# A change to a kernel

A Trainium2 kernel in raw Bass. Each change is traced through the code before it is run; then its result is given, and at the end why.

## The inputs

From the reference program:

~~~python
D_MODEL = 1024
BATCH = 1
SEQ = 256
DEPTH = 2
GRID_W = 64
CTX_LEN = 256
MLA_HEADS = 8
MLA_NOPE = 64
MLA_ROPE = 32
MLA_V = 64
MLA_Q_LORA = 256
MLA_KV_LORA = 128
MLA_SCALE = (MLA_NOPE + MLA_ROPE) ** -0.5
NA_HEADS = 4
NA_HEAD_DIM = 64
NA_WIN_R = 8
NA_WIN_C = 16
NA_COL_BLOCK = 16
NA_KEY_COLS = 32
NA_SCALE = NA_HEAD_DIM ** -0.5
FT_GROUPS = 4
FT_GROUP_DIM = 64
N_EXPERTS = 16
N_GROUPS = 4
EXPERTS_PER_GROUP = N_EXPERTS // N_GROUPS
TOP_K = 2
EXPERT_FF = 256
ROPE_THETA = 10000.0
NORM_EPS = 1e-6
Q_BLOCK = 128
NEG_INF = -1e30
N_BRANCH = 3
MLA_WIDTH = MLA_HEADS * MLA_V
NA_WIDTH = NA_HEADS * NA_HEAD_DIM
FT_WIDTH = FT_GROUPS * FT_GROUP_DIM
IN_SPLITS = (MLA_Q_LORA, MLA_KV_LORA, MLA_ROPE, NA_WIDTH, NA_WIDTH, NA_WIDTH, FT_WIDTH)
IN_WIDTH = sum(IN_SPLITS)
kernel_name = 'hybrid_mla_natten_fnet_groupmoe_block'
_drawn_inputs = setup_inputs
def setup_inputs(seed: int = 0) -> dict:
    key = jax.random.key(seed)
    ks = jax.random.split(key, 32)
    cnt = [0]
    def nrm(shape, scale):
        k = ks[cnt[0]]
        cnt[0] += 1
        return jax.random.normal(k, shape, jnp.float32) * scale
    D = D_MODEL
    L = DEPTH
    return {
        'x': nrm((BATCH, SEQ, D), 1.0),
        'c': nrm((BATCH, D), 1.0),
        'ctx': nrm((BATCH, CTX_LEN, D), 1.0),
        'c_ctx': nrm((D,), 1.0),
        'w_ada': nrm((L, D, 6 * D), 0.5 * D ** -0.5),
        'b_ada': nrm((L, 6 * D), 0.02),
        'norm1_g': 1.0 + nrm((L, D), 0.05),
        'norm2_g': 1.0 + nrm((L, D), 0.05),
        'w_in': nrm((L, D, IN_WIDTH), D ** -0.5),
        'q_norm_g': 1.0 + nrm((L, MLA_Q_LORA), 0.05),
        'w_q_up': nrm((L, MLA_Q_LORA, MLA_HEADS * (MLA_NOPE + MLA_ROPE)), MLA_Q_LORA ** -0.5),
        'kv_norm_g': 1.0 + nrm((L, MLA_KV_LORA), 0.05),
        'w_kv_up': nrm((L, MLA_KV_LORA, MLA_HEADS * (MLA_NOPE + MLA_V)), MLA_KV_LORA ** -0.5),
        'na_rpb': nrm((L, NA_HEADS, 2 * NA_WIN_R - 1, 2 * NA_WIN_C - 1), 0.1),
        'w_gate': nrm((L, D, N_BRANCH * D), D ** -0.5),
        'b_gate': nrm((L, N_BRANCH * D), 0.02),
        'w_br_mla': nrm((L, MLA_WIDTH, D), MLA_WIDTH ** -0.5),
        'w_br_na': nrm((L, NA_WIDTH, D), NA_WIDTH ** -0.5),
        'w_br_ft': nrm((L, FT_WIDTH, D), FT_WIDTH ** -0.5),
        'w_out': nrm((L, D, D), D ** -0.5),
        'router_w': nrm((D, N_EXPERTS), D ** -0.5),
        'router_bias': nrm((N_EXPERTS,), 0.01),
        'w_e_gate': nrm((L, N_EXPERTS, D, EXPERT_FF), D ** -0.5),
        'w_e_up': nrm((L, N_EXPERTS, D, EXPERT_FF), D ** -0.5),
        'w_e_down': nrm((L, N_EXPERTS, EXPERT_FF, D), EXPERT_FF ** -0.5),
        'final_norm_g': 1.0 + nrm((D,), 0.05),
    }
def setup_inputs(seed=0):
    import zlib
    import numpy as np
    out = dict(_drawn_inputs(seed))
    spreads = {}
    factors = {'q_norm_g': 6.754, 'kv_norm_g': 8.0, 'na_rpb': 8.0, 'b_gate': 5.925}
    for name, (base, spread) in spreads.items():
        noise = np.random.default_rng([zlib.crc32(name.encode()), seed]).standard_normal(out[name].shape)
        drawn = base * np.exp(spread * noise) if base else spread * noise
        out[name] = jnp.asarray(drawn.astype(out[name].dtype))
    for name, factor in factors.items():
        out[name] = (out[name] * factor).astype(out[name].dtype)
    return out
~~~

## The kernel

This version passes the check below. Parts that the changes do not touch are left out, as marked.

~~~python
from contextlib import ExitStack
import concourse.bass as bass
from concourse import mybir
import numpy as np
F32 = mybir.dt.float32
F32R = mybir.dt.float32r
ALU = mybir.AluOpType
ACT = mybir.ActivationFunctionType
AX = mybir.AxisListType.X
P = 128
D = 1024
KB = D // P
S_LAT = 256
S_CTX = 256
T = S_LAT + S_CTX
DEPTH = 2
# ... lines 17 to 29 left out
MOD = 6 * KB
CH = 2048
# ... lines 32 to 37 left out
RAW = 5
HALF = CH // 2
# ... lines 40 to 49 left out
def build(nc, wts, xin, vecs, rope, dft, biases, out):
    ctx = ExitStack()
    with ctx:
        base = nc.sbuf_base + (-nc.sbuf_base) % 64
        at = [base]
        def place(name, shape, dt, off=None):
            size = 4 * int(np.prod(shape[1:]))
            o = at[0] if off is None else off
            if off is None:
                at[0] += size + (-size) % 32
            return nc.alloc_sbuf_tensor_at(name, shape, dt, offset=o)
        x = place("x", [P, KB, T], F32)
        h_at = at[0]
        h_hi = place("h_hi", [P, KB, T], F32R)
        h_lo = place("h_lo", [P, KB, T], F32R)
        xc = nc.alloc_sbuf_tensor_at("xc", [P, KB, T], F32, offset=h_at)
        raw = place("raw", [P, RAW, CH], F32)
        raw_at = at[0] - 4 * RAW * CH
        lo = place("lo", [P, RAW, CH], F32R, raw_at)
# ... lines 69 to 78 left out
        mod = place("mod", [P, DEPTH, MOD, 2], F32)
# ... lines 80 to 85 left out
        before = place("before", [P, P], F32)
# ... lines 87 to 90 left out
        A0 = at[0]
        K1 = 1024
# ... lines 93 to 119 left out
        htok_hi = place("htok_hi", [P, 4, D], F32R, A0 + 16 * K1)
        htok_lo = place("htok_lo", [P, 4, D], F32R, A0 + 32 * K1)
        hu = place("hu", [P, 5, D], F32, A0 + 4 * K1)
        yring = place("yring", [P, 2, D], F32, A0 + 24 * K1)
        yt = place("yt", [P, 4, D], F32, A0 + 4 * K1)
# ... lines 125 to 132 stand in the diff
        zeros = place("zeros", [P, D], F32, A0 + 64 * K1)
        rt = place("rt", [P, 14, 4, N_EXP], F32, R0)
        shw = place("shw", [P, 2, KB, N_EXP], F32, R0)
        pairs6 = place("pairs6", [P, 4, 4, 8], F32, R0 + 2 * 256)
        wins = place("wins", [P, 4, 4, 8], F32, R0 + 4 * 256)
# ... lines 138 to 165 left out
        by_slot = nc.dram_tensor("by_slot", [7 * P, D], F32).ap()
        gates_by_slot = nc.dram_tensor("gates_by_slot", [7 * P, 4], F32).ap()
        y_by_slot = [nc.dram_tensor(f"y_by_slot{l}", [(6 - 2 * l) * P + 1, D], F32).ap() for l in range(DEPTH)]
        shift_by_stream = nc.dram_tensor("shift_by_stream", [2, D], F32).ap()
        bank = [ctx.enter_context(nc.psum_tensor(f"bank{i}", [P, 512], F32)) for i in range(8)]
        def sem(name):
# ... lines 172 to 178 stand in the diff
        x_in = [sem(f"x_in{a}") for a in range(4)]
        ada_used = sem("ada_used")
        ada_rows = sem("ada_rows")
        ada_turned = sem("ada_turned")
        ada_mod = sem("ada_mod")
        cst_in = [sem(f"cst_in{l}") for l in range(DEPTH)]
        nab_in = [sem(f"nab_in{l}") for l in range(DEPTH)]
# ... lines 186 to 204 left out
        hrows_put = sem("hrows_put")
        hu_in = [sem("hu_in0"), sem("hu_in1")]
# ... lines 207 to 210 left out
        gshi_done = sem("gshi_done")
        gxhi_done = sem("gxhi_done")
# ... lines 213 to 253 left out
        w_used = sem("w_used")
# ... lines 255 to 262 left out
        def results(n, banks=None, chunk=False):
            got = []
# ... lines 265 to 275 left out
        def items(l):
            got = []
# ... lines 278 to 290 left out
        plan = []
        for l in range(DEPTH):
# ... lines 293 to 331 left out
            n_unit = 4 + n_ext
            shares = [(0, 1), (4,), (5,), (2, 3), (6,)] if l == 0 else [(0, 1), (2,), (3,), (4,)]
            n_step = 4 * len(shares)
# ... lines 335 to 359 left out
        ada = [at_ for pair in pairs for at_ in pair]
# ... lines 361 to 366 left out
        first = {}
        home = []
        stream = [("ada", 0), ("ada", 1), ("mix", 0), ("ada", 2), ("ada", 3), ("ada", 4), ("ada", 5), ("mix", 1),
                  ("ada", 6), ("ada", 7)]
        ring_slot = [0, 1, 2, 3, 4, 0, 1, 3, 4, 0]
        n_split = 0
        n_dram = DEPTH * N_ADA
        for l in range(DEPTH):
            n_step = plan[l]["n_step"]
            first["in", l] = n_split
            first["moe", l] = n_split + N_MIX
            home += [n_dram + i for i in range(N_MIX)]
            e0 = n_dram + N_MIX
            for i in range(n_step):
                at_ = [(l, i // 4, e0 + 3 * (i % 4) + a) for a in range(3)]
                home += at_[:2]
                if i > 0:
                    home.append(down_at)
                down_at = at_[2]
            home.append(down_at)
            n_end = n_split + N_MIX + 3 * n_step
            stream += [("mix", s) for s in range(n_split + (2 if l == 0 else 0), n_split + N_IN + N_UP)]
            late = [("mix", s) for s in range(n_split + N_IN + N_UP, n_end)]
            if l > 0:
                kept = len(stream)
                stream.append(late.pop(0))
            stream += [("ada", 2 * pair_at[l, i] + a) for i in range(len(plan[l]["items"])) if (l, i) in pair_at
                       for a in range(2)]
            stream += late
            n_split = n_end
            n_dram += N_MIX + 3 * N_EXP
        at_ada = {n: p for p, (kind, n) in enumerate(stream) if kind == "ada"}
        at_mix = {n: p for p, (kind, n) in enumerate(stream) if kind == "mix"}
# ... lines 400 to 409 stand in the diff
                step += 1
        ring_turn, ring_prev, last_in = [], [], {}
        for p, slot_ in enumerate(ring_slot):
            ring_prev.append(last_in.get(slot_))
            ring_turn.append(ring_slot[:p].count(slot_))
            last_in[slot_] = p
        def in_halves(p):
            kind, n = stream[p]
            return kind == "mix" and any(first["moe", l] <= n < first["moe", l] + 3 * plan[l]["n_step"] for l in range(DEPTH))
        def raw_wait(p, a):
# ... lines 420 to 428 stand in the diff
            return 6 + g % 2 if g < n_early else 7
        def group_rows(g):
            return rows0[:, g % 2, :] if g < n_early else rows[:, g % 2, :]
        def up_chunk(l, i):
            return first["moe", l] + (3 * i - 1 if i else 0)
        def down_chunk(l, i):
            return first["moe", l] + min(3 * i + 4, 3 * plan[l]["n_step"] - 1)
        def step_halves(l, i):
            got = []
            if i < plan[l]["n_step"]:
                got += range(2 * up_chunk(l, i), 2 * up_chunk(l, i) + 4)
            if i > 0:
                got += range(2 * down_chunk(l, i - 1), 2 * down_chunk(l, i - 1) + 2)
            return got
        def units_of(l, i):
            return plan[l]["shares"][i // 4]
        def parts(l, i):
            return (0, 1) if len(units_of(l, i)) == 2 else (i % 2,)
        def halves_before(l, i):
            return sum(len(units_of(a, b)) for a in range(l + 1) for b in range(plan[a]["n_step"] if a < l else i))
        def turned_at(l, i):
            if i in (2, 3):
                return {a: 4 * (i - 2) + a for a in range(4)}
            if 4 <= i < 12:
# ... lines 453 to 464 stand in the diff
                        kind, n = stream[ring_prev[p]]
                        if kind == "ada":
                            sp.wait_ge(ada_used, n + 1)
                        else:
                            sp.wait_ge(w_used, 2 * n + (a + 1 if in_halves(p) else 2))
                    sp.dma_start(raw_of(p)[:, o:o1], src[:, o:o1]).then_inc(raw_full[ring_slot[p]][a], 16)
            for a in range(4):
                sp.dma_start(x[:, 2 * a:2 * a + 2, :], xin[:, 2 * a:2 * a + 2, :]).then_inc(x_in[a], 16)
            groups = {}
            for p, (kind, n) in enumerate(stream):
                if (kind, n) == ("mix", first["in", 1] + 2):
                    sp.wait_ge(yt_in, 64)
                if kind == "ada":
                    l, c = ada[n]
                    load(p, wts[l * N_ADA + c])
                elif isinstance(home[n], int):
                    load(p, wts[home[n]])
                else:
                    l, u, c = home[n]
                    if (l, u) not in groups:
                        if u < 2:
                            sp.wait_ge(gx_done, 2 * l + u + 1)
                        r = plan[l]["code"][u]
                        groups[l, u] = sp.value_load(group_of_step[0:1, r:r + 1], min_val=0, max_val=N_GRP - 1)
                    load(p, wts[bass.ds(groups[l, u] * 12 + c, 1)].rearrange("o p n -> (o p) n"))
            for a in range(4):
                sp.wait_ge(y_done, 2 * a + 2)
                sp.dma_start(out[:, 2 * a:2 * a + 2, :], x[:, 2 * a:2 * a + 2, 0:S_LAT]).then_inc(y_out, 16)
            sp.wait_ge(y_out, 64)
        @block.gpsimd
        def _(pool):
# ... lines 496 to 518 left out
            for l in range(DEPTH):
# ... lines 520 to 530 left out
                nt, ns = (4, 2) if l == 0 else (2, 1)
                L = plan[l]
                n_unit = L["n_unit"]
                if l == 0:
# ... lines 535 to 537 left out
                    for u_ in range(2, n_unit):
                        pool.dma_start(by_slot[u_ * P:(u_ + 1) * P, :], zeros[:]).then_inc(zeros_put, 16)
                    pool.dma_start(gates_by_slot.rearrange("(p a) c -> p (a c)", p=P), zeros[:, 0:28]).then_inc(zeros_put, 16)
                    for a in range(DEPTH):
                        pool.dma_start(y_by_slot[a][(6 - 2 * a) * P:(6 - 2 * a) * P + 1, :], zeros[0:1, :]).then_inc(zeros_put, 16)
                    pool.wait_ge(ada_mod, ada_upto[0])
                    for st in range(2):
                        pool.dma_start(shift_by_stream[st].rearrange("(k p) -> p k", p=P), mod[:, 0, 24:32, st],
# ... lines 546 to 553 left out
                if l == 0:
                    pool.wait_ge(shift_put, 32)
                    for st in range(2):
                        pool.dma_start(shrow[:, st, :], shift_by_stream[st].partition_broadcast(P)).then_inc(shift_in, 16)
                    pool.wait_ge(zeros_put, 16 * (n_unit + 1))
                t0 = 4 * l
                pool.wait_ge(slot_i_done, l + 1)
                for t in range(nt):
# ... lines 562 to 567 stand in the diff
                        .then_inc(gates_put, 16)
# ... lines 569 to 579 stand in the diff
                    pool.dma_start(y_by_slot[l][u_ * P:(u_ + 1) * P, :], yring[:, u_ % 2, :]).then_inc(y_put[u_ % 2], 16)
                for a in range(2):
                    pool.wait_ge(y_put[a], 16 * (3 * l + (n_unit - 1) // 2))
                for t in range(nt):
                    pool.indirect_dma_start(yt[:, t, :], None, y_by_slot[l], bass.IndirectOffsetOnAxis(slot_y[:, t:t + 1], 0))\
                        .then_inc(yt_in, 16)
        @block.scalar
        def _(act):
            n_sq = [0]
            n_norm = [0]
            def half_high(g):
# ... lines 591 to 593 left out
                if g >= N_HI:
                    act.wait_ge(w_used, g - N_HI + 1)
                nc.scalar.copy(w_hi[:, g % N_HI, :], raw_of(c)[:, o:o + HALF]).then_inc(hi_done, 1)
# ... lines 597 to 599 left out
            def chunk_done(s):
                act.wait_ge(w_used, 2 * s + 2)
# ... lines 602 to 629 left out
            def mod_rows(g):
# ... lines 631 to 633 left out
                nc.scalar.copy(group_rows(g), bank[group_bank(g)][:]).then_inc(ada_rows, 1)
            def copies(l, nt):
                n0 = l * KB
                for kb in range(KB):
# ... lines 638 to 647 left out
                    for st in range(nt // S_LAT):
                        c = slice(st * S_LAT, (st + 1) * S_LAT)
                        ins = nc.scalar.activation(h_hi[:, kb, c], tmp[:, kb % 2, c], ACT.Identity,
                                                   bias=mod[:, l, kb, st:st + 1])
# ... lines 652 to 669 left out
            for l in range(DEPTH):
# ... lines 671 to 679 left out
                for i, (b, was) in enumerate(L["qlat"]):
                    nc.scalar.copy(lat[:, i, 0:nq], bank[b][:, 0:nq]).then_inc(lat_done, 1)
# ... lines 682 to 685 left out
                nc.scalar.copy(lat[:, 2, :], bank[b][:]).then_inc(lat_done, 1)
# ... lines 687 to 694 left out
                for i, (b, was) in enumerate(L["naq"]):
                    nc.scalar.activation(naq[:, i, 0:nq], bank[b][:, 0:nq], ACT.Identity, scale=NA_SCALE).then_inc(free[b], 1)
# ... lines 697 to 699 left out
                def lat_high(i):
                    n = nq if i < 2 else T
                    act.wait_ge(latn_done, 3 * l + i + 1)
                    nc.scalar.copy(lat_hi[:, i, 0:n], lat[:, i, 0:n]).then_inc(lathi_done, 1)
# ... lines 704 to 709 left out
                for i, (b, was) in enumerate(L["nak"]):
                    nc.scalar.copy(nak[:, i, :], bank[b][:]).then_inc(free[b], 1)
                high(s0 + 6)
                chunk_done(s0 + 5)
                for i in range(0, nq // P, 2):
                    b, was = L["navu"][i]
                    nc.scalar.copy(u[:, i, :], bank[b][:, CW:2 * CW]).then_inc(ua_done, 1)
                high(s0 + 7)
                for i in (0, 2):
                    b, was = L["navu"][i]
                    nc.scalar.copy(nav[:, i, :], bank[b][:, 0:CW]).then_inc(free[b], 1)
                def spectrum(g):
                    b, was = L["ftp"][g]
                    act.wait_ge(full[b], nth(b, was))
                    nc.scalar.copy(fpq[g % 2][:], bank[b][:]).then_inc(free[b], 1)
                def fourier_high(g):
                    b, was = L["fto"][g]
                    act.wait_ge(full[b], nth(b, was))
                    t0 = (g // 2) * S_LAT
                    nc.scalar.copy(o_sp[:, 6 + g % 2, 0, t0:t0 + S_LAT], bank[b][:, 0:S_LAT]).then_inc(ohi_done, 1)
                def keys(i):
# ... lines 731 to 733 left out
                    nc.scalar.copy(k[0:64, 2 * i + 1, :], bank[b][64:128, :]).then_inc(free[b], 1)
# ... lines 735 to 744 left out
                for i in (0, 2):
                    b, was = L["vup"][i]
                    act.wait_ge(full[b], nth(b, was))
                    nc.scalar.copy(v[:, i, :], bank[b][:]).then_inc(free[b], 1)
# ... lines 749 to 751 left out
                def softmax(i):
                    kind, h, q0, k0, nk = its[i]
                    for qb in range(2):
                        b, was = L["S"][i][qb]
                        act.wait_ge(max_done, 2 * (n0 + i) + qb + 1)
                        nc.scalar.activation(prob[:, i % 2, qb, 0:nk * P], bank[b][:, 0:nk * P], ACT.Exp,
                                             bias=smx[:, i % 2, 2 + qb:3 + qb], scale=1.0,
# ... lines 759 to 764 left out
                def out_high(i):
                    kind, h, q0, k0, nk = its[i]
# ... lines 767 to 769 left out
                    nc.scalar.copy(o_sp[:, ob, 0, q0:q0 + S_LAT], bank[b][:, 0:S_LAT]).then_inc(ohi_done, 1)
# ... lines 771 to 790 left out
                for j in range(N_MERGE):
                    M = L["merge"][j]
                    for a in range(3):
# ... lines 794 to 796 left out
                        for c in range(2):
# ... lines 798 to 801 left out
                            nc.scalar.activation(g3[:, a, c, 0:nq], bank[b][:, 0:nq], ACT.Sigmoid,
                                                 bias=vec[:, col:col + 1]).then_inc(free[b], 1)
                    for c in range(2):
                        half_high(2 * s + 4 + c)
                        act.wait_ge(m_done, 2 * (N_MERGE * l + j) + c + 1)
                        nc.scalar.copy(m_hi[:, 2 * j + c, 0:nq], g3[:, 0, c, 0:nq]).then_inc(mhi_done, 1)
                    s += 1
                preload(ACT.Sqrt)
                nt, ns = nq // P, nq // S_LAT
                for j in range(N_OUT):
# ... lines 812 to 818 left out
                    if ns == 2 and j >= 2:
# ... lines 820 to 822 left out
                        nc.scalar.copy(sh4[0:4, (j - 2) * 512:(j - 1) * 512], bank[b][0:4, :]).then_inc(free[b], 1)
# ... lines 824 to 830 left out
                nc.scalar.copy(lrow[:, 0:nq], bank[b][:, 0:nq]).then_inc(lrow_done, 1)
# ... lines 832 to 847 left out
                n_step, n_unit = L["n_step"], L["n_unit"]
                def slot_rows():
                    b, was = L["ind"][0]
                    act.wait_ge(full[b], nth(b, was))
                    nc.scalar.copy(in_slot[0:4, :], bank[b][0:4, 0:2 * P]).then_inc(free[b], 1)
                if ns == 2:
                    slot_rows()
                half_high(2 * s)
                for r in range(KB // 2):
                    b, was = L["gs"][r]
                    act.wait_ge(full[b], nth(b, was))
                    if ns == 2:
                        ins = nc.scalar.copy(h_hi[:, 2 * r:2 * r + 2, 0:2 * P], bank[b][:].rearrange("p (k n) -> p k n", k=2))
                    else:
                        for kb in (2 * r, 2 * r + 1):
                            ins = nc.scalar.activation(h_hi[:, kb, 0:2 * P], bank[b][:, kb % 2 * 2 * P:kb % 2 * 2 * P + 2 * P],
                                                       ACT.Identity, bias=mod[:, l, 24 + kb, 0:1])
                    ins.then_inc(gshi_done, 1)
# ... lines 866 to 869 left out
                i0 = 0 if l == 0 else plan[0]["n_step"]
                last = n_unit - 1
                def more(g):
                    if g + N_HI < N_HALF:
                        half_high(g + N_HI)
# ... lines 875 to 884 stand in the diff
                    for r, (b, was) in zip(parts(l, i), L["gu"][i]):
                        nc.scalar.activation(s_act[:, r, :], bank[b][:, 0:FF], ACT.Silu).then_inc(silu_done, 1)
                def hidden_high(i):
                    b, was = L["hdT"][i]
                    n = FF * len(L["gu"][i])
                    act.wait_ge(full[b], nth(b, was))
                    nc.scalar.copy(hdT_hi[:, i % 2, 0:n], bank[b][:, 0:n]).then_inc(hdhi_done, 1)
                def rows_out(p):
                    chunk_done(down_chunk(l, 4 * p + 3))
                    for u_ in L["shares"][p]:
                        b, was = L["Y"][u_][0]
                        if u_ >= 2:
                            act.wait_ge(y_put[u_ % 2], 16 * (3 * l + L["order"].index(u_) // 2))
                        nc.scalar.copy(yring[:, u_ % 2, 0:512], bank[b][:]).then_inc(free[b], 1)
                def rows_high():
                    chunk_done(down_chunk(l, n_step - 1))
                    for c, (b, was) in enumerate(L["Y"][last]):
                        nc.scalar.copy(yl_hi[:, c * 512:(c + 1) * 512], bank[b][:]).then_inc(yhi_done, 1)
                for i in range(n_step + 1):
                    hs = step_halves(l, i)
                    blocks = turned_at(l, i)
                    if i == n_step:
# ... lines 907 to 924 left out
                    if i == 0:
                        b, was = L["row"][0]
                        act.wait_ge(full[b], nth(b, was))
                        nc.scalar.copy(sbr[:, 0:nq], bank[b][:, 0:nq]).then_inc(free[b], 1)
# ... lines 929 to 941 left out
        def _(dve):
# ... lines 943 to 947 left out
            def half_low(g):
# ... lines 949 to 951 left out
                nc.vector.tensor_tensor(lo_of(c)[:, o:o + HALF], raw_of(c)[:, o:o + HALF],
                                        w_hi[:, g % N_HI, :].bitcast(F32), ALU.subtract).then_inc(lo_done, 1)
# ... lines 954 to 956 left out
            def chunk_done(s):
                dve.wait_ge(w_used, 2 * s + 2)
# ... lines 959 to 1059 left out
            for l in range(DEPTH):
# ... lines 1061 to 1085 left out
                def lat_low(i):
                    n = nq if i < 2 else T
                    dve.wait_ge(lathi_done, 3 * l + i + 1)
                    nc.vector.tensor_tensor(lat_lo[i][:, 0:n], lat[:, i, 0:n], lat_hi[:, i, 0:n].bitcast(F32),
                                            ALU.subtract).then_inc(latlo_done, 1)
# ... lines 1091 to 1119 left out
                def fourier_low(g):
                    b, was = L["fto"][g]
                    dve.wait_ge(ohi_done, o0 + g + 1)
                    t0 = (g // 2) * S_LAT
# ... lines 1124 to 1126 left out
                def keys(i):
# ... lines 1128 to 1130 left out
                    else:
                        dve.wait_ge(w_used, 2 * s0 + 15)
# ... lines 1133 to 1152 left out
                def maxima(i):
                    kind, h, q0, k0, nk = its[i]
# ... lines 1155 to 1165 left out
                def normalise(i):
                    kind, h, q0, k0, nk = its[i]
# ... lines 1168 to 1173 left out
                def out_low(i):
                    kind, h, q0, k0, nk = its[i]
# ... lines 1176 to 1206 left out
                for j in range(N_MERGE):
                    M = L["merge"][j]
# ... lines 1209 to 1211 left out
                    def gated(a, c):
                        bg, wasg = M["gate"][2 * a + c]
                        dve.wait_ge(free[bg], wasg + 1)
# ... lines 1215 to 1229 left out
                    dve.wait_ge(w_used, 2 * s + 1)
# ... lines 1231 to 1246 left out
                nt, ns = nq // P, nq // S_LAT
# ... lines 1248 to 1313 left out
                nc.vector.tensor_tensor(by_stream, by_stream, shift[:, 0:ns, :].rearrange("p s (o e) -> p s o e", o=1)
                                        .to_broadcast([P, ns, nt // ns, N_EXP]), ALU.add).then_inc(z_done, 1)
# ... lines 1316 to 1408 left out
                n_unit, n_step = L["n_unit"], L["n_step"]
                last = n_unit - 1
# ... lines 1411 to 1417 left out
                else:
                    stt(group_of_step[:, 1:4], past_of[:, 0:3], 1.0, ahead[:, 1:4], ALU.mult, ALU.subtract).then_inc(gx_done, 1)
                t0 = 0 if l == 0 else 4
                for t in range(nt):
                    dve.wait_ge(htok_done, t0 + t + 1)
                    nc.vector.scalar_tensor_tensor(out=htok_lo[:, t, :], in0=xtok[:, t, :], scalar=rs[:, t:t + 1],
# ... lines 1424 to 1433 stand in the diff
                    dve.wait_ge(gshi_done, KB // 2 * l + r + 1)
                    if ns == 2:
                        ins = nc.vector.tensor_tensor(h_lo[:, 2 * r:2 * r + 2, 0:2 * P], bank[b][:].rearrange("p (k n) -> p k n", k=2),
                                                      h_hi[:, 2 * r:2 * r + 2, 0:2 * P].bitcast(F32), ALU.subtract)
                    else:
                        for kb in (2 * r, 2 * r + 1):
                            ins = stt(h_lo[:, kb, 0:2 * P], bank[b][:, kb % 2 * 2 * P:kb % 2 * 2 * P + 2 * P], mod[:, l, 24 + kb, 0:1],
                                      h_hi[:, kb, 0:2 * P].bitcast(F32), ALU.add, ALU.subtract)
# ... lines 1442 to 1460 left out
                if ns == 2:
                    dve.wait_ge(shift_in, 32)
                for t in range(nt):
                    (stt(xtok[:, t, :], xtok[:, t, :], rs[:, t:t + 1], shrow[:, t // 2, :], ALU.mult, ALU.add) if ns == 2 else
                     nc.vector.tensor_scalar(xtok[:, t, :], xtok[:, t, :], rs[:, t:t + 1], None, ALU.mult))                        .then_inc(hrows_done, 1)
                i0 = 0 if l == 0 else plan[0]["n_step"]
                def more(g):
                    if g + N_HI < N_HALF:
# ... lines 1469 to 1479 stand in the diff
                        dve.wait_ge(silu_done, halves_before(l, i) + a + 1)
                        nc.vector.scalar_tensor_tensor(out=hid[:, r, :], in0=bank[b][:, FF:2 * FF],
                                                       scalar=gsl[:, u_, i % 4:i % 4 + 1], in1=s_act[:, r, :],
                                                       op0=ALU.mult, op1=ALU.mult).then_inc(free[b], 1)
                def hidden_low(i):
                    b, was = L["hdT"][i]
                    n = FF * len(L["gu"][i])
                    dve.wait_ge(hdhi_done, i0 + i + 1)
                    nc.vector.tensor_tensor(hdT_lo[:, i % 2, 0:n], bank[b][:, 0:n], hdT_hi[:, i % 2, 0:n].bitcast(F32),
                                            ALU.subtract).then_inc(free[b], 1)
                def rows_out(p):
                    chunk_done(down_chunk(l, 4 * p + 3))
                    for u_ in L["shares"][p]:
                        b, was = L["Y"][u_][1]
                        if u_ >= 2:
                            dve.wait_ge(y_put[u_ % 2], 16 * (3 * l + L["order"].index(u_) // 2))
                        nc.vector.tensor_copy(yring[:, u_ % 2, 512:1024], bank[b][:]).then_inc(free[b], 1)
                def rows_low():
                    for c, (b, was) in enumerate(L["Y"][last]):
                        dve.wait_ge(yhi_done, 2 * l + c + 1)
                        nc.vector.tensor_tensor(yl_lo[:, c * 512:(c + 1) * 512], bank[b][:],
                                                yl_hi[:, c * 512:(c + 1) * 512].bitcast(F32), ALU.subtract)\
# ... lines 1502 to 1564 left out
            dve.wait_ge(spread_used, DEPTH + 1)
# ... lines 1566 to 1570 left out
        def _(pe):
# ... lines 1572 to 1576 left out
            def three(o, l_hi, l_lo, r_hi, r_lo, start, stop):
                nc.tensor.matmul(o, l_hi, r_hi, start=start, stop=False)
                nc.tensor.matmul(o, l_hi, r_lo, start=False, stop=False)
                return nc.tensor.matmul(o, l_lo, r_hi, start=False, stop=stop)
# ... lines 1581 to 1617 left out
            def feature_half(s, a, results_, nt):
# ... lines 1619 to 1622 left out
                for kb in range(4 * a, 4 * a + 4):
                    for c, (b, was) in enumerate(results_):
                        wh, wl = wide(s, kb, c * P)
                        ins = three(bank[b][:, 0:nt], wh, wl, h_hi[:, kb, 0:nt], h_lo[:, kb, 0:nt],
                                    kb == 0, kb == KB - 1)
                ins.then_inc(w_used, 1)
# ... lines 1629 to 1633 left out
            def condition_half(m, half):
# ... lines 1635 to 1640 left out
                if m == n_early and half == 0:
                    pe.wait_ge(free[plan[0]["ada"][0]], plan[0]["ada"][1])
# ... lines 1643 to 1672 left out
            for l in range(DEPTH):
# ... lines 1674 to 1682 left out
                def latent(kb):
                    pe.wait_ge(hlo_done, l * KB + kb + 1)
                    pe.wait_ge(lo_done, 2 * s0 + kb // 2 + 1)
                    for c, (b, was) in enumerate(L["qlat"] + L["kvlat"]):
                        n = nq if c < 2 else T
                        wh, wl = wide(s0 + kb // 4, kb % 4, c * P, P, 512)
                        ins = three(bank[b][:, 0:n], wh, wl, h_hi[:, kb, 0:n], h_lo[:, kb, 0:n], kb == 0, kb == KB - 1)
                    if kb % 2 == 1:
                        ins.then_inc(w_used, 1)
# ... lines 1692 to 1714 left out
                for half in range(4):
                    s = s0 + 4 + half // 2
                    pe.wait_ge(lo_done, 2 * s + half % 2 + 1)
                    for i, res in enumerate(L["navu"]):
# ... lines 1719 to 1723 left out
                        for kb in (2 * half, 2 * half + 1):
                            wh, wl = wide(s, kb % 4, 0, n, 512)
                            ins = three(bank[b][:, 0:n], h_hi[:, kb, t], h_lo[:, kb, t], wh, wl, kb == 0, kb == KB - 1)
                    ins.then_inc(w_used, 1)
# ... lines 1728 to 1730 left out
                def query(h):
# ... lines 1732 to 1734 left out
                    for kb in range(2):
                        pe.wait_ge(lo_done, 2 * (s0 + 6) + kb + 1)
                        wh, wl = wide(s0 + 6, kb, h * P, P, 1024)
                        ins = three(bank[b][:, 0:nq], wh, wl, lat_hi[:, kb, 0:nq], lat_lo[kb][:, 0:nq], kb == 0, kb == 1)
                        if h == HEADS - 1:
                            ins.then_inc(w_used, 1)
# ... lines 1741 to 1760 left out
                def key(i):
# ... lines 1762 to 1765 left out
                    wh, wl = wide(s0 + 7, 0, i * P)
                    three(bank[b][:], wh, wl, lat_hi[:, 2, :], lat_lo[2], True, True)\
                        .then_inc(full[b] if i < 3 else w_used, 1)
                def value(i):
# ... lines 1770 to 1773 left out
                    wh, wl = wide(s0 + 7, 0, HALF, 512)
                    three(bank[b][:], lat_hi[:, 2, i * P:(i + 1) * P], lat_lo[2][:, i * P:(i + 1) * P], wh, wl, True, True)\
                        .then_inc(full[b] if i < 3 else w_used, 1)
# ... lines 1777 to 1794 left out
                def score_block(i, qb):
                    kind, h, q0, k0, nk = its[i]
# ... lines 1797 to 1815 left out
                def turn_probs(i):
                    kind, h, q0, k0, nk = its[i]
# ... lines 1818 to 1827 left out
                def values(i):
                    kind, h, q0, k0, nk = its[i]
# ... lines 1830 to 1856 left out
                for j in range(N_MERGE):
                    M = L["merge"][j]
# ... lines 1859 to 1863 left out
                    for half in range(2):
                        pe.wait_ge(lo_done, 2 * s + half + 1)
                        for c in range(2):
                            for a, (k0, k1) in (((0, (0, 4)),), ((1, (4, 6)), (2, (6, 8))))[half]:
                                b, was = M["br"][c][a]
                                claim((b, was))
                                for kb in range(k0, k1):
                                    wh, wl = wide(s, kb, c * P)
# ... lines 1872 to 1875 left out
                        ins.then_inc(w_used, 1)
                    s += 1
                nt, n_step, n_unit = nq // P, L["n_step"], L["n_unit"]
                ns, last = nq // S_LAT, n_unit - 1
# ... lines 1880 to 1915 left out
                for j in range(N_OUT):
                    for res in L["out"][j]:
                        claim(res)
                    for a in range(2):
                        pe.wait_ge(lo_done, 2 * s + a + 1)
                        for c, (b, was) in enumerate(L["out"][j]):
                            for kb in range(4 * a, 4 * a + 4):
                                pe.wait_ge(mlo_done, 8 * l + kb + 1)
                                wh, wl = wide(s, kb, c * P)
# ... lines 1925 to 1928 left out
                        ins.then_inc(w_used, 1)
# ... lines 1930 to 1984 left out
                t0 = 0 if l == 0 else 4
# ... lines 1986 to 1994 left out
                def gathered_high(kb):
# ... lines 1996 to 1999 left out
                    for t in range(nt):
                        pe.wait_ge(htok_done, t0 + t + 1)
                        pe.wait_ge(perm_done, t0 + t + 1)
                        nc.tensor.matmul(bank[b][:, o:o + 2 * P], htok_hi[:, t, kb * P:(kb + 1) * P], perm[:, t, :],
                                         start=(kb % 2 == 0 and t == 0), stop=False, skip_group_check=True)
                def gathered_low(kb):
                    b, was = L["gs"][kb // 2]
                    o = kb % 2 * 2 * P
                    for t in range(nt):
                        pe.wait_ge(htlo_done, t0 + t + 1)
# ... lines 2010 to 2020 left out
                if ns == 2:
# ... lines 2022 to 2024 left out
                def up(i, a):
                    s = up_chunk(l, i) + a // 2
# ... lines 2027 to 2030 left out
                    if i % 4 == 0 and i > 0 and a == 0:
                        for bg, wasg in L["gx"][0:KB] if units_of(l, i)[-1] in turned_units(l, 0) else L["gx"]:
                            pe.wait_ge(free[bg], wasg + 1)
                    for u_, (b, was) in zip(units_of(l, i), L["gu"][i]):
                        for kb in (2 * a, 2 * a + 1):
# ... lines 2036 to 2045 stand in the diff
                    claim((b, was))
                    for a, (r, (bg, wasg)) in enumerate(zip(parts(l, i), L["gu"][i])):
                        pe.wait_ge(free[bg], wasg + 1)
                        for f in range(2):
                            o = a * FF + f * P
                            ins = nc.tensor.transpose(bank[b][:, o:o + P], hid[:, r, f * P:(f + 1) * P], ident[:])
                    ins.then_inc(full[b], 1)
                def down(i):
# ... lines 2054 to 2056 left out
                    if j == 0:
                        for u_ in units_of(l, i):
                            for res in L["Y"][u_]:
                                claim(res)
                    pe.wait_ge(free[bt], wast + 1)
                    for kb in range(2):
                        pe.wait_ge(lo_done, 2 * s + kb + 1)
                        for a, u_ in enumerate(units_of(l, i)):
                            o = a * FF + kb * P
                            for c, (b, was) in enumerate(L["Y"][u_]):
                                wh, wl = wide(s, kb, c * 512, 512, 1024)
                                ins = three(bank[b][:], hdT_hi[:, i % 2, o:o + P], hdT_lo[:, i % 2, o:o + P],
                                            wh, wl, j == 0 and kb == 0, j == 3 and kb == 1)
                        ins.then_inc(w_used, 1)
                def rows_turned(n):
                    b, was = L["gx"][n]
                    claim((b, was))
                    pe.wait_ge(hu_in[n // KB], 16 * (l + 1))
# ... lines 2075 to 2078 left out
                def back_turned(m):
                    b, was = L["back"][m]
                    claim((b, was))
                    pe.wait_ge(yt_in, 16 * (t0 + nt))
# ... lines 2083 to 2165 left out
def _chunks(i):
    got = [_over_width(i["w_ada"][l]) for l in range(DEPTH)]
# ... lines 2168 to 2195 left out
def _vectors(i):
# ... lines 2197 to 2201 left out
    cols.append(np.tile(i["router_bias"][None], (P, 1)))
# ... lines 2203 to 2256 left out
~~~

## The check

Each version is built for the chip and then run in the instruction-level simulator with its race detector on. The run must end, and the outputs must be finite and agree with the reference within bounds. A version can fail by a data race, a semaphore race, a deadlock, NaN or inf, wrong values, a read of memory that it has not written, or a refusal by the build. The simulator fills memory that was never written with NaN and refuses most reads of bytes that still belong to an earlier tile. The race detector takes semaphore waits and drains, with what follows from them, as order. Queue order serves between TensorE's matmuls and transposes, except in the row-tile case below; on another engine it does not order a compute instruction's write after an earlier compute instruction's read, whatever the distance. It also counts as data races, when nothing orders them, two engines on one PSUM bank and 32-partition quadrant, reads included; two matmuls from different row tiles of one tiling mode into one bank and quadrant; and two Pool instructions in which different Q7 cores both read or both write the same 16 partitions, the cores being counted from each operand's start partition. A wait on an engine's compute instruction covers its earlier compute instructions. Most reads of SBUF or PSUM bytes last written under another tensor's name are refused, padding included.

## Change 1, to the kernel above

~~~diff
--- before.py
+++ after.py
@@ -125,8 +125,10 @@
         tq = place("tq", [P, 2, T], F32, A0 + 24 * K1)
         yl_hi = place("yl_hi", [P, D], F32R, A0 + 20 * K1)
         yl_lo = place("yl_lo", [P, D], F32R, A0)
-        hx_hi = place("hx_hi", [P, KB, 3 * P], F32R, A0 + 32 * K1)
-        hx_lo = place("hx_lo", [P, KB, 3 * P], F32R, A0 + 44 * K1)
+        hx_hi = place("hx_hi", [P, 3, KB, P], F32R, A0 + 32 * K1)
+        hx_lo = place("hx_lo", [P, 3, KB, P], F32R, A0 + 44 * K1)
+        more_raw = [place(f"more_raw{a}", [P, CH], F32, A0 + (36 + 12 * a) * K1) for a in range(2)]
+        more_lo = [place(f"more_lo{a}", [P, CH], F32R, A0 + (36 + 12 * a) * K1) for a in range(2)]
         shrow = place("shrow", [P, 2, D], F32, A0 + 48 * K1)
         perm = place("perm", [P, 4, 2 * P], F32R, A0 + 56 * K1)
         permT = place("permT", [P, T], F32R, A0 + 60 * K1)
@@ -172,7 +174,7 @@
             return ctx.enter_context(nc.semaphore(name))
         full = [sem(f"bank_full{i}") for i in range(8)]
         free = [sem(f"bank_free{i}") for i in range(8)]
-        raw_full = [[sem(f"raw_full{i}_{a}") for a in range(2)] for i in range(RAW)]
+        raw_full = [[sem(f"raw_full{i}_{a}") for a in range(2)] for i in range(RAW + 2)]
         hi_done = sem("hi_done")
         lo_done = sem("lo_done")
         vec_in = sem("vec_in")
@@ -400,10 +402,15 @@
         assert sorted(at_ada) == list(range(len(ada)))
         N_HALF = 2 * n_split
         ring = (1, 2, 4, 0, 3)
+        wide_ring = [(first["moe", l] + (40, 5)[l], first["moe", l] + 3 * plan[l]["n_step"]) for l in range(DEPTH)]
         step = 0
         while len(ring_slot) < len(stream):
             p = len(ring_slot)
-            if p > kept and stream[p][0] == "ada":
+            kind, n = stream[p]
+            r = [n - a for a, b in wide_ring if a <= n < b] if kind == "mix" else []
+            if r and r[0] % 7 < 2:
+                ring_slot.append(RAW + r[0] % 7)
+            elif p > kept and stream[p][0] == "ada":
                 ring_slot.append(ring[(step + (p - kept - 1) % 4) % 5])
             else:
                 ring_slot.append(ring[step % 5])
@@ -420,9 +427,9 @@
             a = a if in_halves(p) else 0
             return raw_full[ring_slot[p]][a], 16 * sum(ring_slot[b] == ring_slot[p] and (a == 0 or in_halves(b)) for b in range(p + 1))
         def raw_of(p):
-            return raw[:, ring_slot[p], :]
+            return more_raw[ring_slot[p] - RAW] if ring_slot[p] >= RAW else raw[:, ring_slot[p], :]
         def lo_of(p):
-            return lo[:, ring_slot[p], :]
+            return more_lo[ring_slot[p] - RAW] if ring_slot[p] >= RAW else lo[:, ring_slot[p], :]
         def acc_from(n):
             return 7 + 5 * (n // 2) if n else 0
         def group_bank(g):
@@ -453,12 +460,17 @@
                 return {1: KB + i - 4}
             return {}
         def turned_units(l, n):
-            return range(2, 4) if (n < KB) == (l > 0) else range(4, plan[l]["n_unit"])
+            return (2, 3) if (n < KB) == (l > 0) else tuple(range(plan[l]["n_unit"] - 1, 3, -1))
         block = ctx.enter_context(nc.Block())
         @block.sync
         def _(sp):
             sp.dma_start(vec[:], vecs).then_inc(vec_in, 16)
             def load(p, src):
+                if ring_slot[p] >= RAW and stream[p][1] - wide_ring[0][0] in (0, 1):
+                    sp.wait_ge(w_used, 2 * up_chunk(0, 11) + 4)
+                elif ring_slot[p] >= RAW and stream[p][1] - wide_ring[1][0] in (0, 1):
+                    bg, wasg = plan[1]["gs"][-1]
+                    sp.wait_ge(free[bg], wasg + 1)
                 parts_ = ((0, HALF), (HALF, CH)) if in_halves(p) else ((0, CH),)
                 for a, (o, o1) in enumerate(parts_):
                     if ring_prev[p] is not None:
@@ -562,6 +574,11 @@
                     pool.wait_ge(hrows_done, t0 + t + 1)
                     pool.indirect_dma_start(by_slot, bass.IndirectOffsetOnAxis(slot_i[:, t:t + 1], 0), xtok[:, t, :], None)\
                         .then_inc(hrows_put, 16)
+                pool.wait_ge(gshi_done, KB // 2 * (l + 1))
+                pool.wait_ge(hrows_put, 16 * (t0 + nt))
+                for a, (u0, u1) in enumerate(((4, n_unit), (2, 4)) if l == 0 else ((2, 4), (4, n_unit))):
+                    pool.dma_start(hu[:, u0 - 2:u1 - 2, :], by_slot[u0 * P:u1 * P, :].rearrange("(u p) d -> p u d", p=P))\
+                        .then_inc(hu_in[a], 16)
                 pool.wait_ge(g4_done, l + 1)
                 for t in range(nt):
                     pool.indirect_dma_start(gates_by_slot, bass.IndirectOffsetOnAxis(slot_i[:, t:t + 1], 0), g4[:, t, :], None)\
@@ -569,11 +586,6 @@
                 pool.wait_ge(gates_put, 16 * (t0 + nt))
                 pool.dma_start(gsl[:, 2:n_unit, :], gates_by_slot[2 * P:n_unit * P, :].rearrange("(u p) c -> p u c", p=P))\
                     .then_inc(gates_in, 16)
-                pool.wait_ge(gshi_done, KB // 2 * (l + 1))
-                pool.wait_ge(hrows_put, 16 * (t0 + nt))
-                for a, (u0, u1) in enumerate(((4, n_unit), (2, 4)) if l == 0 else ((2, 4), (4, n_unit))):
-                    pool.dma_start(hu[:, u0 - 2:u1 - 2, :], by_slot[u0 * P:u1 * P, :].rearrange("(u p) d -> p u d", p=P))\
-                        .then_inc(hu_in[a], 16)
                 for u_ in L["order"][:-1]:
                     for b, was in L["Y"][u_]:
                         pool.wait_ge(free[b], was + 1)
@@ -875,10 +887,12 @@
                 def extra_high(n):
                     b, was = L["gx"][n]
                     act.wait_ge(full[b], nth(b, was))
-                    w = P * len(turned_units(l, n))
-                    to = h_hi[:, n % KB, 2 * P:4 * P] if turned_units(l, n)[0] == 2 else hx_hi[:, n % KB, 0:w]
-                    (nc.scalar.copy(to, bank[b][:, 0:w]) if ns == 2 else
-                     nc.scalar.activation(to, bank[b][:, 0:w], ACT.Identity, bias=mod[:, l, 24 + n % KB, 0:1]))\
+                    k_ = len(turned_units(l, n))
+                    to = (h_hi[:, n % KB, 2 * P:4 * P].rearrange("p (u n) -> p u n", u=2) if turned_units(l, n)[0] == 2 else
+                          hx_hi[:, 0:k_, n % KB, :])
+                    got = bank[b][:, 0:k_ * P].rearrange("p (u n) -> p u n", u=k_)
+                    (nc.scalar.copy(to, got) if ns == 2 else
+                     nc.scalar.activation(to, got, ACT.Identity, bias=mod[:, l, 24 + n % KB, 0:1]))\
                         .then_inc(gxhi_done, 1)
                 def silu(i):
                     chunk_done(up_chunk(l, i) + 1)
@@ -1424,10 +1438,10 @@
                                                    in1=htok_hi[:, t, :].bitcast(F32), op0=ALU.mult, op1=ALU.subtract)\
                       .then_inc(htlo_done, 1)
                 dve.wait_ge(htlo_done, t0 + nt)
-                def unshifted(to, hi, kb, b, n):
+                def unshifted(to, hi, kb, got):
                     if ns == 2:
-                        return nc.vector.tensor_tensor(to, bank[b][:, 0:n], hi.bitcast(F32), ALU.subtract)
-                    return nc.vector.scalar_tensor_tensor(out=to, in0=bank[b][:, 0:n], scalar=mod[:, l, 24 + kb, 0:1],
+                        return nc.vector.tensor_tensor(to, got, hi.bitcast(F32), ALU.subtract)
+                    return nc.vector.scalar_tensor_tensor(out=to, in0=got, scalar=mod[:, l, 24 + kb, 0:1],
                                                           in1=hi.bitcast(F32), op0=ALU.add, op1=ALU.subtract)
                 def gathered_low(r):
                     b, was = L["gs"][r]
@@ -1469,11 +1483,11 @@
                         half_low(g + N_HI)
                 def extra_low(n):
                     b, was = L["gx"][n]
-                    w = P * len(turned_units(l, n))
-                    dve.wait_ge(gxhi_done, 2 * KB * l + n + 1)
-                    to, hi = ((h_lo[:, n % KB, 2 * P:4 * P], h_hi[:, n % KB, 2 * P:4 * P]) if turned_units(l, n)[0] == 2 else
-                              (hx_lo[:, n % KB, 0:w], hx_hi[:, n % KB, 0:w]))
-                    unshifted(to, hi, n % KB, b, w).then_inc(free[b], 1)
+                    k_ = len(turned_units(l, n))
+                    to, hi = ([h[:, n % KB, 2 * P:4 * P].rearrange("p (u n) -> p u n", u=2) for h in (h_lo, h_hi)]
+                              if turned_units(l, n)[0] == 2 else [h[:, 0:k_, n % KB, :] for h in (hx_lo, hx_hi)])
+                    dve_in = bank[b][:, 0:k_ * P].rearrange("p (u n) -> p u n", u=k_)
+                    unshifted(to, hi, n % KB, dve_in).then_inc(free[b], 1)
                 def hidden(i):
                     for a, (r, (b, was)) in enumerate(zip(parts(l, i), L["gu"][i])):
                         u_ = units_of(l, i)[a]
@@ -2036,10 +2050,12 @@
                             if i == 0:
                                 bg, wasg = L["gs"][kb // 2]
                                 pe.wait_ge(free[bg], wasg + 1)
-                            hh, hl = (h_hi, h_lo) if u_ < 4 else (hx_hi, hx_lo)
-                            c = slice(u_ % 4 * P, u_ % 4 * P + P)
+                            if u_ < 4:
+                                hh, hl = [h[:, kb, u_ * P:u_ * P + P] for h in (h_hi, h_lo)]
+                            else:
+                                hh, hl = [h[:, L["n_unit"] - 1 - u_, kb, :] for h in (hx_hi, hx_lo)]
                             wh, wl = wide(s, kb % 4, 0, 512, 512)
-                            ins = three(bank[b][:], hh[:, kb, c], hl[:, kb, c], wh, wl, kb == 0, kb == KB - 1)
+                            ins = three(bank[b][:], hh, hl, wh, wl, kb == 0, kb == KB - 1)
                     ins.then_inc(w_used, 1)
                 def turn(i):
                     b, was = L["hdT"][i]
~~~

### Trace

1. The hunks, in order.
- `hx_hi`/`hx_lo` become unit-major `[P, 3, KB, P]` at the same offsets; `more_raw`/`more_lo` (two 8 KiB slots) are laid over them.
- `raw_full` gains two slot pairs.
- `wide_ring` sends some MoE chunks to slots 5 and 6.
- `raw_of`/`lo_of` choose between the two rings.
- `turned_units` returns tuples, the upper units in descending order.
- `load` gets two first-use waits.
- The Pool `hu` loads move ahead of the gate traffic.
- `extra_high`, `unshifted` and `extra_low` take 3-D operands.
- `up` indexes `hx` by `n_unit - 1 - u_`.

2. Bytes relative to A0. `hx_hi` takes 3*8*128*4 = 12 KiB, 32..44K, in unit blocks 32..36, 36..40, 40..44. `hx_lo` takes 44..56K, in blocks 44..48, 48..52, 52..56. `more_raw0` is 36..44K and `more_raw1` is 48..56K. The new slots therefore cover exactly blocks 1 and 2 of both tensors and stay clear of `perm` at 56K and `yring` at 24..32K. Nothing advances `at[0]`, so space does not grow.

3. Do blocks match units? Layer 0 has `n_unit` 7. For n = 0..7, `(n < KB) == (l > 0)` is False, so the tuple is (6, 5, 4). For n = 8..15 it is (2, 3). `extra_high` copies bank columns 0:384, split u=3, to blocks 0, 1, 2. `up` reads block 6-u: unit 6 at 0, 5 at 1, 4 at 2. Layer 1 has `n_unit` 5: n < 8 gives (2, 3), later n gives (4,), read at block 0. This agrees provided `rows_turned` lays units out in tuple order; its inner loop is left out. `hu_in[n // KB]` still matches the load order: layer 0 loads units 4..6 first.

4. Operand shapes. `h_hi[:, kb, 2 * P:4 * P]` split u=2 gives [P,2,128], as does `got` with k_=2. `hx_hi[:, 0:3, kb, :]` is [P,3,128] with a unit stride of 1024 elements. The bank input has at most 384 fp32, one bank. DVE has one PSUM tensor input and one SBUF tensor input; a `[P,1]` pointer scalar does not count. In `up`, `hh` is a dense [P,128]. All legal.

5. Which chunks move? Layer 0 has 20 steps, 60 chunks, and its wide range starts at 40: relative 40, 41, 47, 48, 54, 55. Layer 1 has 16 steps, 48 chunks, starting at 5: 5, 6, 12, 13, ..., 40, 41, 47. The retained `step += 1` stands in the else branch, so the old ring skips these chunks. `ring_prev` is computed from the final slots, and every reuse of the new slots waits `2 * n + (a + 1 ...)` on the previous tenant.

6. Does chunk 40 overwrite units 4 or 5? Layer 0 shares are (0,1), (4), (5), (2,3), (6), so unit 5 ends at step 11. `up_chunk(0, 11)` is 32 relative; its up uses chunks 32 and 33. The wait `2 * up_chunk(0, 11) + 4` equals 2*33+2, the end of chunk 33. PE increments `w_used` after those matmuls. DVE's reads of `hx_hi` in `extra_low` precede `free[gx]`, which PE waits on at step 4. Blocks 1 and 2 are dead then; unit 6 uses block 0 at steps 16..19. Closed for both new slots.

7. Can that wait stall SP forever? Chunk 39 must be loaded before 40, and with five ordinary slots it already waits for chunk 34, later than 33. The new wait adds no cycle. Middle trip: chunk 47 waits on 40; down chunk 40 belongs to step 12 and is used before 47. Last trip: 54 and 55 follow 47 and 48. PE numbering is consistent: step i uses 3i-1, 3i, then 3i+1.

8. Layer 1, chunks 5 and 6. The region held `htok_lo`, 32..40K for two tiles. SP waits `free[bg]` for `gs[-1]`, raised after the last DVE gathered subtraction, which follows PE's last gather matmul reading `htok_lo`. TensorE matmuls complete in order, and the wait covers DVE's earlier instructions. `shrow` is filled and read only for `ns == 2`. Layer 1's extras write only block 0, outside both slots. For deadlock: the gather needs chunks before MoE chunk 5 for its preceding projections, and `up(0)` itself waits on the gathered banks. ACT's `half_high(2 * s)` needs only chunk 0. Lines 866-869 are left out, but the depth of `N_HI` halves does not show a need for chunk 5.

9. Names and halves. SP writes `more_raw*`; ACT and DVE read it through `raw_of`; DVE writes `more_lo*` over it and PE reads that through the weight view, whose body is left out. This is the same relation as `raw`/`lo`. `raw_full` has a pair for each slot 0..6, and the prior tenant's same half is used before that half is reloaded, so increments of different loads do not mix. `raw_wait` counts only halves on the same slot.

10. Does the new block order expose `shrow` (48..56K) in layer 0? The first `extra_low` now writes at 44K, 48K and 52K, so into `shrow` at once. It waits `gxhi_done`, from ACT after `full[gx]`, from PE after `hu_in`, from Pool after `hrows_put` and `hrows_done`, which covers the DVE reads of `shrow`. ACT's `hx_hi` write over `htok_lo` is likewise behind PE's gather. Ordered.

11. The moved `hu` loads, 4..24K. They keep `gshi_done` = 4(l+1), so PE has read `htok_hi` (16..24K overlaps), and `hrows_put` = 64 for layer 0 and 96 for layer 1, so the row scatters have landed. Only `g4_done`, `gates_put` and the `gsl` issue are no longer ahead. Printed routing scratch lies at R0. The gathered products need `htlo_done` and `perm_done`, not gates, so no cycle shows. The `gsl` load keeps its own `gates_put` wait. DVE lines 1442-1460 are left out; no printed one touches the `hu` range between rows and gates.

12. End of use. Layer 0's last wide chunks, 54 and 55, are used by step 18, before unit 6's last `up` read of `hx` at step 19, so waits guarding this area formerly suffice still. In layer 1 chunk 47 is the last down chunk and outlives the `hx` reads. `rows_high` waits `chunk_done(down_chunk(l, n_step - 1))` before the tail continues on ACT, and DVE's `rows_low` follows `yhi_done`. Printed tail buffers lie outside 36..56K.

13. Forecast: a pass is most likely. The riskiest access is SP's write of chunks 40 and 41 over the `hx` blocks of units 4 and 5, closed by `sp.wait_ge(w_used, 2 * up_chunk(0, 11) + 4)`. The residual risk is in left-out consumers: the column order in `rows_turned`, the weight view, and unprinted buffers in 36..56K.

Verdict before the run: it passes the check (chance of passing: 79 in 100).

### Result

The version failed with a data race.

~~~text
PsumBankConflict: PSUM bank conflict (core 0): DVE READ(bank3) and the earlier Activation READ(bank3) both use PSUM bank 3, partitions 0-31, and nothing orders them: the earlier instruction is Activation instruction #310 and engine DVE is only synchronized with Activation instructions through #309.
Prior Instruction I-2845 : ACT TensorCopy wait:S[bank_full3]>=16 out=[dt.float32r@hx_hi_109_set:[[3072, 128], [1024, 3], [1, 128]]] in=[dt.float32@bank3_set:[[512, 128], [1, 384]]]  update:S[gxhi_done]++1
Current Instruction I-5323 : DVE TensorTensor out=[dt.float32r@hx_lo_110_set:[[3072, 128], [1024, 3], [1, 128]]] in=[dt.float32@bank3_set:[[512, 128], [1, 384]], dt.float32@hx_hi_109_set:[[3072, 128], [1024, 3], [1, 128]]] op=AluOpType.subtract  update:S[bank_free3]++1
~~~

## Trying a fix

DVE's `I-5323` in `extra_low` reads `bank3` while ACT's `I-2845` in `extra_high` may still be reading it; the message says ACT is #310 and DVE is synchronized only through #309. Both handle the same `gx` result: ACT copies 384 columns to `hx_hi` and increments `gxhi_done`, and DVE subtracts that `hx_hi`. The change deleted `dve.wait_ge(gxhi_done, 2 * KB * l + n + 1)` with the old `w` line, leaving neither the bank nor the operand ordered. Step 10 relied on that missing wait. A repair has to supply ACT's completion before `unshifted`. `extra_high` increments once for each `n`, 16 per layer, so the old count still fits. PE's `bank_full` would not order the two readers. `gathered_low` and `hidden_low` keep their waits on `gshi_done` and `hdhi_done`.

~~~diff
--- before.py
+++ after.py
@@ -1487,4 +1487,5 @@
                     to, hi = ([h[:, n % KB, 2 * P:4 * P].rearrange("p (u n) -> p u n", u=2) for h in (h_lo, h_hi)]
                               if turned_units(l, n)[0] == 2 else [h[:, 0:k_, n % KB, :] for h in (hx_lo, hx_hi)])
+                    dve.wait_ge(gxhi_done, 2 * KB * l + n + 1)
                     dve_in = bank[b][:, 0:k_ * P].rearrange("p (u n) -> p u n", u=k_)
                     unshifted(to, hi, n % KB, dve_in).then_inc(free[b], 1)
~~~

Each DVE subtraction again follows its own ACT copy, so the shared bank, `hx_hi`, and the chain behind the first write over `shrow` are all ordered. The wait stood there before the change, and ACT's copy does not need DVE's subtraction of the same result, so no cycle is expected. The first fault may hide another one, in the new slots at 36..56K or in the earlier `hu` loads, which rest partly on left-out lines. A pass remains likely. Chance of passing: 82 in 100.

The patched version passed the check.

The run confirms the restored wait and its count in the simulator with the race detector on; the patched version was not run on a chip. The patch cures the fault. It gives up no part of the change, only the unsafe overlap of the DVE subtraction with ACT's copy of the same result. The new slots and the earlier `hu` loads passed together with it, and no run tested either alone. No other printed place needs mending.

## Why change 1 failed

The deciding rule is in the check's text and in the Trainium skill's page "PSUM — Partial Sum Buffer": two engines must not use one bank and quadrant at once, reads included. Before the change, `dve.wait_ge(gxhi_done, 2 * KB * l + n + 1)` kept the subtraction behind ACT's copy. That page records ScalarE and VectorE reads together raising `PSUM_COLLISION` and mostly returning wrong data. A chip is exposed wherever the two overlap, and `hx_lo` could also be computed from old `hx_hi` bytes.

The trace in hindsight. Step 10 is where the trace went wrong. It says of the first `extra_low`: "It waits `gxhi_done`, from ACT after `full[gx]`". That describes a removed line; the added lines hold only `k_`, `to, hi`, `dve_in` and the call. Listing the removed lines of that hunk and looking for the wait among the added ones would have shown the fault.

Step 1 reduced the hunk to "take 3-D operands", and step 4 checked only shapes, so the loss passed unseen. Step 6 is also weakened: `free[gx]` comes from DVE alone, and without the wait it no longer implies that ACT's copy has finished. The patched version gives steps 6 and 10 back the order on which they rest. Step 13 is also wrong where it places the residual risk in left-out consumers: the fault stands in printed lines of the diff.

To carry over. When a change rewrites a helper, set the removed lines against the added ones and account for every `wait_ge`, even where the edit appears to concern only operand shapes. A wait may be dropped only where something else that the check takes as order still gives the order that it gave, or where that order is no longer needed.
